# A change to a kernel

A Trainium2 kernel in raw Bass. Each change is traced through the code before it is run; then its result is given, and at the end why.

## The inputs

From the reference program:

~~~python
D_MODEL = 1024
BATCH = 1
SEQ = 256
DEPTH = 1
N_Q_HEADS = 8
N_KV_HEADS = 2
HEAD_DIM = 64
WINDOW = 128
ATTN_BLOCK = WINDOW
ROPE_THETA = 10000.0
MLSTM_HEADS = 4
MLSTM_HEAD_DIM = 128
MLSTM_CHUNK = 64
CONV_WIDTH = 4
D_FF = -(-8 * D_MODEL // (3 * 256)) * 256
NORM_EPS = 1e-6
ATTN_Q_WIDTH = N_Q_HEADS * HEAD_DIM
ATTN_KV_WIDTH = N_KV_HEADS * HEAD_DIM
MLSTM_WIDTH = MLSTM_HEADS * MLSTM_HEAD_DIM
IN_SPLIT_SIZES = (ATTN_Q_WIDTH, ATTN_KV_WIDTH, ATTN_KV_WIDTH,
                  MLSTM_WIDTH, MLSTM_WIDTH, MLSTM_WIDTH, MLSTM_WIDTH,
                  MLSTM_HEADS, MLSTM_HEADS, D_MODEL, D_MODEL)
IN_WIDTH = sum(IN_SPLIT_SIZES)
MIX_A = D_MODEL // 2
MIX_B = D_MODEL - MIX_A
CHUNK = 128
A_GROUPS = 4
A_GROUP_DIM = MIX_A // A_GROUPS
B_HEAD_DIM = 64
B_HEADS = MIX_B // B_HEAD_DIM
LORA_W = 64
LORA_A = 64
LORA_G = 160
RWKV_COLS = 3 * MIX_B + LORA_W + LORA_A + LORA_G
IN_COLS = 2 * MIX_A + RWKV_COLS
ALPHA = (2 * DEPTH) ** 0.25
BETA = (8 * DEPTH) ** -0.25
def setup_inputs(seed=0):
    out = dict(first_inputs(seed))
    for name, value in second_inputs(seed + 1).items():
        if name != "x":
            out[name + "_2"] = value
    return out
def setup_inputs(seed=0):
    import zlib
    import numpy as np
    out = dict(_drawn_inputs(seed))
    spreads = {}
    factors = {'conv_b': 8.0,
     'attn_sinks': 8.0,
     'mlstm_norm_w': 3.187,
     'g_post_ffn': 2.826,
     'emb_ln_b_2': 2.793,
     'b_ada_2': 4.908,
     'sg_ln_g_2': 29.749,
     'sg_ln_b_2': 64.0,
     'b_s_2': 6.971,
     'w_up_2': 8.0,
     'a0_2': 8.0,
     'a_up_2': 2.899,
     'k_k_2': 23.105,
     'k_a_2': 7.474,
     'r_k_2': 2.978,
     'lnx_g_2': 27.967,
     'lnx_b_2': 64.0,
     'ln1_b_2': 2.819,
     'ln2_b_2': 2.906}
    for name, (base, spread) in spreads.items():
        noise = np.random.default_rng([zlib.crc32(name.encode()), seed]).standard_normal(out[name].shape)
        drawn = base * np.exp(spread * noise) if base else spread * noise
        out[name] = __import__('jax').numpy.asarray(drawn.astype(out[name].dtype))
    for name, factor in factors.items():
        out[name] = (out[name] * factor).astype(out[name].dtype)
    return out
~~~

## The kernel

This version passes the check below. Parts that the changes do not touch are left out, as marked.

~~~python
import math
import numpy as np
import concourse.bass as bass
from concourse import mybir
from contextlib import ExitStack
S = 256
D = 1024
P = 128
MT = S // P
KT = D // P
FF = 2816
FT = FF // P
HQ, HG, DH = 8, 2, 64
# ... lines 14 to 22 stand in the diff
GN_EPS = 64e-5
ALPHA = 2 ** 0.25
TWO_PI_1 = 6.28125
# ... lines 26 to 32 left out
for _name, _n in (("ident", 128), ("attn", 256), ("chunk_t", 128), ("ws", 128), ("ar", 128), ("low", 64),
                  ("b8", 64), ("o8", 64), ("o16", 64), ("o32", 64), ("eye2", 64), ("pairs", 128),
# ... lines 35 to 38 left out
def constants():
# ... lines 40 to 62 left out
    put("pairs", p // L == f // L)
# ... lines 64 to 71 left out
ROWS1 = (("g_pre_mix", 8), ("g_pre_ffn", 8), ("conv_w", 32), ("conv_b", 8))
ROWS2 = (("mu_shift_2", 15), ("w0_2", 4), ("a0_2", 4), ("k_k_2", 4), ("k_a_2", 4),
         ("r_k_2", 4), ("lnx_g_2", 4), ("lnx_b_2", 4), ("b_s_2", 4))
def first_rows(rows):
    at, out = 0, {}
    for name, n in rows:
        out[name] = (at, at + n)
        at += n
    return out, at
def stream():
    head = ["c0", "c1", "c2", "c3", "o_if", "qm", "km", "c4", "vm", "c5", "qa", "c6", "kva", "c7", "g0", "c8", "g1",
            "c9", "g2", "g3", "ba0", "ba1", "bm0", "bm1", "wo0", "wo1"]
    first = [x for j in range(FT // 2) for x in ([f"ff{j}"] + ([f"c{10 + j // 2}"] if j % 2 else []))]
    first += [x for i in range(FT // 2) for x in ([f"dA{i}"] + ([f"c{15 + i // 3}"] if i in (1, 4, 7) else []))]
# ... lines 86 to 92 stand in the diff
ITEMS = stream()
def build(nc, A, out):
    fp = mybir.dt.float32
# ... lines 96 to 99 left out
    with ctx:
        sems = {}
        def sem(name):
            if name not in sems:
                sems[name] = ctx.enter_context(nc.semaphore(name))
            return sems[name]
# ... lines 106 to 112 left out
        def rounded(name, at, shape):
            return nc.alloc_sbuf_tensor_at(name, [P] + shape, fr, offset=arena_at + 4 * at)
        hh = rounded("hh", ARENA, [KT, S])
        hl = rounded("hl", ARENA + 2048, [KT, S])
        raw = sb("raw", [P, RAW, SLOT])
        whi = ctx.enter_context(nc.sbuf_tensor("whi", [P, HL, SLOT], fr))
        wlo = ctx.enter_context(nc.sbuf_tensor("wlo", [P, HL, SLOT], fr))
        acc = sb("acc", [P, 2, 512])
        xt = sb("xt", [P, MT, D])
        xn = sb("xn", [P, MT * D])
        bc = sb("bc", [P, 4, D])
        bcs = sb("bcs", [P, 3, 512])
        bsm = sb("bsm", [P, 16])
        gg = sb("gg", [P, D])
        cst = sb("cst", [P, CONST_N])
        vraw = hreg[:, 0:256].rearrange("p (i n) -> p i n", i=2)
        v1, n1 = first_rows(ROWS1)
        v2, n2 = first_rows(ROWS2)
# ... lines 131 to 134 left out
        cc = sb("cc", [P, 2, 8])
# ... lines 136 to 141 left out
        def region(at, n):
            assert at + n <= ARENA, (at, n)
            return arena[:, at:at + n]
# ... lines 145 to 168 left out
        wT = bc[:, 2, :].rearrange("p (h m n) -> p h m n", h=HM, m=MT)
        sw = bc[:, 3, :].rearrange("p (h m n) -> p h m n", h=HM, m=MT)
# ... lines 171 to 177 left out
        ffh, ffl = rounded("ffh", 0, [FT, S]), rounded("ffl", FT * S, [FT, S])
        sil = region(2 * FT * S, 2 * 512).rearrange("p (b n) -> p b n", b=2)
        ffp = region(2 * FT * S + 1024, 2 * 512).rearrange("p (b n) -> p b n", b=2)
# ... lines 181 to 187 left out
        tmp = [take(1024).rearrange("p (j n) -> p j n", j=4) for _ in range(7)]
# ... lines 189 to 194 left out
        xs = bc[:, 2, 512:768].rearrange("p (j n) -> p j n", j=4)
        us = bc[:, 2, 768:1024].rearrange("p (j n) -> p j n", j=4)
# ... lines 197 to 204 left out
        lup = bc[:, 0, 0:512]
        gu0 = bc[:, 0, 512:1024]
        gu1 = bc[:, 1, 0:512]
        wsr = bc[:, 1, 512:1024].rearrange("p (g n) -> p g n", g=4)
        wsT = bc[:, 2, 0:512].rearrange("p (g n) -> p g n", g=4)
        gmT = bc[:, 3, :].rearrange("p (j n) -> p j n", j=4)
# ... lines 211 to 213 left out
        def wsrc(w, r0, nk, c0, n):
            return w[0, r0:r0 + nk * P, c0:c0 + n].rearrange("(k p) n -> p k n", p=P)
        def cut(buf, i, nk, n):
            return buf[:, i, 0:nk * n].rearrange("p (k n) -> p k n", k=nk)
        IN1 = {"o_if": (2304, 520), "qm": (768, 512), "km": (1280, 512), "vm": (1792, 512), "qa": (0, 512),
               "kva": (512, 256), "g0": (2824, 512), "g1": (3336, 512), "g2": (3848, 512), "g3": (4360, 512)}
        IN2 = {"pu": (0, 512), "pv": (512, 512), "r": (1024, 512), "k": (1536, 512), "v": (2048, 512),
               "lora": (2560, 288)}
# ... lines 222 to 269 stand in the diff
        POOL_ITEMS = ["pu", "ff0", "gf0"]
        counts = {"dve": 0, "pool": 0}
        ready = []
        for name, *_ in order:
            who = "pool" if name in POOL_ITEMS else "dve"
            counts[who] += 1
            ready.append((who, counts[who]))
        of_split = {o[6]: b for b, o in enumerate(order) if o[6] is not None}
        def piece_place(a):
# ... lines 279 to 285 left out
                return bank[2 * (a % 2)], a - 1 if a == 17 else 0
            if a in (18, 19):
                return bank[a - 12], 0
# ... lines 289 to 318 stand in the diff
        @block.sync
        def _(sp):
            sp.dma_start(xt[:, :, :], A["x"][0].rearrange("(m p) n -> p m n", p=P)).then_inc(sem("x_in"), 16)
            for b, (_, _, nk, width, parts, _, _) in enumerate(order):
                if b >= RAW:
                    who, count = ready[b - RAW]
                    sp.wait_ge(sem(f"{who}_blocks"), count)
                for src, a, z in parts:
                    sp.dma_start(cut(raw, b % RAW, nk, width)[:, :, a:z], src).then_inc(sem(f"raw{b % RAW}_in"), 16)
# ... lines 328 to 332 left out
        def _(pool):
# ... lines 334 to 341 left out
            def start_piece(a):
                i, c0 = PIECES[a]
                if a >= 2:
                    pool.wait_ge(sem("piece_done"), a - 1)
                pool.memset(acc[:, a % 2, :], 0.0).then_inc(sem("acc_zero"), 1)
                pool.wait_ge(sem("acc_zero"), a + 1)
                pool.dma_start(acc[0:1, a % 2, :], (A["b_ada"], A["b_ada_2"])[i][0:1, c0:c0 + 512])\
                    .then_inc(sem(f"acc{a % 2}_started"), 16)
            def spread(dst, src, s):
                pool.dma_start(dst, src.partition_broadcast(P)).then_inc(s, 16)
            def prepare(name):
                if name[0] == "c" and int(name[1:]) >= 1:
                    a = int(name[1:])
                    for x in ([] if a == 21 else [22, 23] if a == 22 else [a + 1] if a < 23 else []):
                        start_piece(x)
                if name in POOL_ITEMS:
# ... lines 358 to 376 stand in the diff
            pool.dma_start(lup[0:64, :], A["w_up_2"][0]).then_inc(sem("lora_in"), 16)
            pool.dma_start(lup[64:128, :], A["a_up_2"][0]).then_inc(sem("lora_in"), 16)
            pool.dma_start(gu0, A["g_up_2"][0, 0:128, :]).then_inc(sem("lora_in"), 16)
            pool.dma_start(gu1[96:128, :], A["g_up_2"][0, 128:160, :]).then_inc(sem("lora_in"), 16)
            pool.dma_start(wsr, A["w_s_2"][0].rearrange("g t s -> t g s")).then_inc(sem("ws_in"), 16)
            pool.memset(praw[:, :, 0:1], 0.0).then_inc(sem("pads2"), 1)
            pool.wait_ge(sem("h_ready"), 6)
            pool.memset(ms, 0.0).then_inc(sem("pads2"), 1)
            pool.memset(reset, 1.0).then_inc(sem("pads2"), 1)
            pool.wait_ge(sem("pads2"), 3)
            pool.memset(reset.rearrange("p (q n) -> p q n", q=16)[:, :, 0:1], 0.0).then_inc(sem("pads2"), 1)
# ... lines 388 to 397 stand in the diff
            a = A[name]
            if name == "conv_w":
                return a[0].rearrange("j (t p) -> (j t) p", p=P)
            if name == "b_s_2":
                return a[0]
            if name == "r_k_2":
                return a[0].rearrange("(t h) n -> t (h n)", h=2)
            return a[0].rearrange("(t p) -> t p", p=P)
        @block.scalar
        def _(act):
# ... lines 408 to 412 left out
            def item(name):
                pair, _, z = place[name]
                act.wait_ge(sem("blocks_done"), z)
                return bank[2 * (pair % 2)], bank[2 * (pair % 2) + 1]
# ... lines 417 to 435 stand in the diff
                    act.wait_ge(sem(f"raw{b % RAW}_in"), count)
                    if g >= HL:
                        act.wait_ge(sem("blocks_done"), g - HL + 1)
                    act.activation(whi[:, g % HL, 0:nk * width], raw[:, b % RAW, 0:nk * width], ACT.Copy)\
# ... lines 440 to 452 left out
            def branch_gates(n):
                for h, b in enumerate(item(f"g{n}")):
# ... lines 455 to 458 left out
            for m in range(MT):
                act.activation(xn[:, m * D:(m + 1) * D], xt[:, m, :], ACT.Square,
# ... lines 461 to 467 stand in the diff
            split("qm")
            b0, b1 = item("o_if")
            act.activation(osig[:, 0, :], b0[:, :], ACT.Sigmoid).then_inc(sem("osig_ready"), 1)
            freed("o_if", act.activation(osig[:, 1, :], b1[:, :], ACT.Sigmoid))
            split("km")
            act.wait_ge(sem("angles"), 1)
            act.activation(cossin, rsc[:, 1], ACT.Sin).then_inc(sem("cossin_ready"), 1)
            for t0, name, nxt in ((0, "qm", "vm"), (4, "km", None)):
                for h, b in enumerate(item(name)):
# ... lines 477 to 483 left out
                if nxt:
                    split(nxt)
# ... lines 486 to 493 left out
            for m, b in enumerate(item("vm")):
                ins = act.activation(vaug[:, m, :, 0:128], b[:, :].rearrange("p (h n) -> p h n", h=HM), ACT.Copy)
                ins.then_inc(sem("v_ready"), 1) if m == 0 else freed("vm", ins)
            split("qa")
            split("kva")
# ... lines 499 to 507 left out
            split("g0")
# ... lines 509 to 513 left out
            split("g1")
            branch_gates(0)
            split("g2")
            branch_gates(1)
            split("g3")
# ... lines 519 to 533 left out
            split("ba0")
            split("ba1")
# ... lines 536 to 555 left out
            split("bm0")
            split("bm1")
# ... lines 558 to 561 left out
            split("wo0")
            split("wo1")
# ... lines 564 to 574 left out
            split("ff0")
# ... lines 576 to 582 left out
            def feed_forward(letter, down, n):
                for j in range(FT // 2):
                    if j + 1 < FT // 2:
                        split(f"{letter}{j + 1}")
                    g, _ = item(f"{letter}{j}")
                    q = n * (FT // 2) + j
# ... lines 589 to 594 left out
                for i in range(FT // 2):
                    split(f"{down}{i}")
            feed_forward("ff", "dA", 0)
            act.wait_ge(sem("blocks_done"), place["dA10"][2])
# ... lines 599 to 604 left out
            split("pu")
            std(5, 126, 128)
            scale_h(2)
            for name, dst, nxt in (("pu", gu, "pv"), ("pv", gv, "r")):
                split(nxt)
                act.wait_ge(sem("h_ready"), 6)
                for m, b in enumerate(item(name)):
# ... lines 612 to 616 left out
            for t0, name, nxt in ((0, "r", "k"), (4, "k", "v"), (8, "v", "lora")):
                split(nxt)
                for h, b in enumerate(item(name)):
# ... lines 620 to 622 left out
            b0, b1 = item("lora")
            act.activation(praw[:, 12:14, 1:257], b0[:, :].rearrange("p (t n) -> p t n", t=2), ACT.Copy)\
               .then_inc(sem("praw_ready"), 1)
            freed("lora", act.activation(praw[:, 14, 1:257], b1[:, 0:256], ACT.Copy))
# ... lines 627 to 634 left out
            for n, (dst, off) in enumerate(((lw, "w0_2"), (av, "a0_2"))):
# ... lines 636 to 652 left out
            for n, dst in enumerate((btok, ktok, vtok)):
# ... lines 654 to 668 left out
            split("wo2")
# ... lines 670 to 673 left out
            split("wo3")
            split("gf0")
# ... lines 676 to 680 left out
        def _(dve):
# ... lines 682 to 686 left out
            def item(name):
                pair, _, z = place[name]
                dve.wait_ge(sem("blocks_done"), z)
                return bank[2 * (pair % 2)], bank[2 * (pair % 2) + 1]
            def freed(name, ins):
                ins.then_inc(sem(f"pair{place[name][0] % 2}_free"), 1)
# ... lines 693 to 700 stand in the diff
            def rms_rows(n):
                dve.wait_ge(sem("squares"), 2 * n + 2)
# ... lines 703 to 705 left out
            def pair_wait(name):
                dve.wait_ge(sem(f"pair{place[name][0] % 2}_free"), place[name][0] // 2 + 1)
            def collect_piece(a, gpost=None):
                i, c0 = PIECES[a]
                dve.wait_ge(sem("piece_done"), a + 1)
                b0, _ = piece_place(a)
                if a in GATES:
                    dst = gg[:, c0 % 1024:c0 % 1024 + 512]
                    ins = dve.tensor_copy(dst, b0[:, :]) if gpost is None else \
                        TT(dst, b0[:, :], gpost[:, c0 % 1024:c0 % 1024 + 512], ALU.mult)
                else:
                    ins = dve.tensor_copy(modT[:, i, c0 // P:c0 // P + 4], b0[:, 0:4])
                ins.then_inc(sem("piece_used"), 1)
                dve.wait_ge(sem("piece_used"), a + 1)
            def gains(u, g):
                i, c0 = u // 2, (32 if u % 2 else 8)
                sc = modT[:, i, c0:c0 + 8]
# ... lines 723 to 726 left out
            def scale_h(u):
# ... lines 728 to 733 left out
                for n in range(2):
                    t = slice(4 * n, 4 * n + 4)
                    dve.wait_ge(sem("hh_ready"), 2 * u + n + 1)
                    TT(hl[:, t, :], hx[:, t, :], hh[:, t, :].bitcast(fp), ALU.subtract).then_inc(sem("h_ready"), 1)
            prepare("c0")
            for i, (dst, n) in enumerate(((v1T, n1), (v2T, n2))):
# ... lines 740 to 749 left out
            collect_piece(3)
            gains(0, v1T[:, v1["g_pre_mix"][0]:v1["g_pre_mix"][1]])
# ... lines 752 to 758 stand in the diff
            for m in range(MT):
                for f in range(2):
# ... lines 761 to 767 left out
            for piece in (TWO_PI_1, TWO_PI_2, TWO_PI_3):
                a2, r2 = (v.rearrange("p m f c -> p (m f c)") for v in (ang, red))
                step(STT(a2, r2, -piece, a2, ALU.mult, ALU.add))
# ... lines 771 to 777 stand in the diff
            dve.wait_ge(sem("osig_ready"), 1)
            dve.wait_ge(sem(f"pair{place['o_if'][0] % 2}_free"), place["o_if"][0] // 2 + 1)
# ... lines 780 to 791 stand in the diff
                else:
                    dve.wait_ge(sem(f"pair{place[name][0] % 2}_free"), place[name][0] // 2 + 1)
# ... lines 794 to 796 left out
                for j in range(1, 4):
                    step(STT(qk[:, t, :], conv_in[:, t, j:j + 256], w(j), qk[:, t, :], ALU.mult, ALU.add))
# ... lines 799 to 805 stand in the diff
                return rows[0:4, i, :].rearrange("p (c n) -> p c n", c=NCH)
            dve.wait_ge(sem("log_ready"), 1)
# ... lines 808 to 829 left out
            prepare("kva")
# ... lines 831 to 843 left out
            for m, b in enumerate(item("qa")):
# ... lines 845 to 857 left out
                    step(TT(q4[:, g, :, 0, :], fa[:, g, :, 0, :], fb[:, g, :, 1, :], ALU.subtract))
                    step(TT(q4[:, g, :, 1, :], fa[:, g, :, 1, :], fb[:, g, :, 0, :], ALU.add))
# ... lines 860 to 866 stand in the diff
                dve.nop().then_inc(sem("qr_ready"), 1)
                step(dve.tensor_copy(va[:, m, :], b[:, 128:256]))
                dve.nop().then_inc(sem("va_ready"), 1)
            dve.nop().then_inc(sem(f"pair{place['kva'][0] % 2}_free"), 1)
# ... lines 871 to 877 stand in the diff
            step(dve.tensor_copy(st[:, 64:96], bank[7][:, 0:32]))
            step(dve.tensor_copy(st[:, 96:112], bank[7][:, 32:48]))
# ... lines 880 to 884 left out
                            C("chunk_t").unsqueeze(1).to_broadcast([P, MT, P]), ALU.add))
            dve.nop().then_inc(sem("arg_ready"), 1)
# ... lines 887 to 893 stand in the diff
                TT(kw[:, m, :, :], bank[4 + m][:, :].rearrange("p (h n) -> p h n", h=HM), bcast(wk, 128), ALU.mult)\
                    .then_inc(sem("kw_ready"), 1)
# ... lines 896 to 902 left out
            collect_piece(9, bc[:, 0, :])
# ... lines 904 to 916 left out
            sink = bsm[:, 8:16]
# ... lines 918 to 989 left out
            for n in range(4):
                dve.wait_ge(sem(f"pair{place[f'g{n}'][0] % 2}_free"), place[f"g{n}"][0] // 2 + 1)
            prepare("bm0")
            for n in range(2):
                if n:
                    prepare("bm1")
                for h, b in enumerate(item(f"ba{n}")):
# ... lines 997 to 999 left out
                dve.nop().then_inc(sem(f"pair{place[f'ba{n}'][0] % 2}_free"), 1)
            for n in range(2):
                for h, b in enumerate(item(f"bm{n}")):
# ... lines 1003 to 1005 left out
                dve.nop().then_inc(sem(f"pair{place[f'bm{n}'][0] % 2}_free"), 1)
# ... lines 1007 to 1012 left out
            def post_rms(n, banks, free, squares):
# ... lines 1014 to 1026 left out
                for name in free:
                    dve.nop().then_inc(sem(f"pair{place[name][0] % 2}_free"), 1)
# ... lines 1029 to 1034 left out
            dve.wait_ge(sem("std_ready"), 3)
            for m in range(MT):
                TS(xn[:, m * D:(m + 1) * D], xt[:, m, :], st[:, 4 + m:5 + m], None, ALU.mult)\
# ... lines 1038 to 1049 stand in the diff
                    _, up = item(name)
                    dve.wait_ge(sem("sil_ready"), q + 1)
                    if j >= 2:
# ... lines 1053 to 1055 left out
                    dve.nop().then_inc(sem(f"pair{place[name][0] % 2}_free"), 1)
# ... lines 1057 to 1060 left out
                    at = names.index(name) + 1
                    while names[at][0] == "c":
                        a = int(names[at][1:])
                        collect_piece(a, gpost if a in GATES else None)
                        at += 1
                for i in range(FT // 2):
# ... lines 1067 to 1073 stand in the diff
            feed_forward("ff", "dA", 0, 10, bc[:, 1, :])
            dve.wait_ge(sem("blocks_done"), place["dA10"][2])
            post_rms(1, [(bank[4], bank[5]), (bank[6], bank[7])], (), 4)
            def layer_norm(n, g, b):
# ... lines 1078 to 1085 left out
                dve.wait_ge(sem("std_ready"), n)
                for m in range(MT):
                    step(TS(xt[:, m, :], xt[:, m, :], mv[:, m, 0:1], st[:, 126 + m:127 + m], ALU.subtract, ALU.mult))
# ... lines 1089 to 1095 stand in the diff
            scale_h(2)
            prepare("pv")
            dve.wait_ge(sem("ws_turned"), 1)
# ... lines 1099 to 1112 left out
            dve.wait_ge(sem("gstd_ready"), 1)
            for m in range(MT):
                step(TS(gv[:, m, :], gv[:, m, :], mv[:, m, 0:1], st[:, 132 + m:133 + m], ALU.subtract, ALU.mult))
# ... lines 1116 to 1125 stand in the diff
            pair_wait("pu")
            prepare("lora")
            for m in range(MT):
                dve.wait_ge(sem("sg_done"), m + 1)
                for g in range(4):
                    c0 = v2["b_s_2"][0] + g
                    step(STT(gu[:, m, 128 * g:128 * g + 128], bank[4 + m][:, 128 * g:128 * g + 128],
                             v2T[:, c0:c0 + 1], gu[:, m, 128 * g:128 * g + 128], ALU.add, ALU.mult))
# ... lines 1134 to 1150 left out
            for name in ("r", "k", "v", "lora"):
# ... lines 1152 to 1156 left out
            def col(name, j):
                c0 = v2[name][0] + j
                return v2T[:, c0:c0 + 1]
# ... lines 1160 to 1207 left out
            for n, dst in enumerate((gB, gK)):
# ... lines 1209 to 1242 left out
            for lvl, name in enumerate(("o16", "o32", None)):
# ... lines 1244 to 1293 left out
            prepare("wo3")
            w0, w1 = item("wo2"), item("wo3")
            post_ln([(w0[0], w1[0]), (w0[1], w1[1])])
# ... lines 1297 to 1303 stand in the diff
            feed_forward("gf", "dB", 1, 22, None)
            dve.wait_ge(sem("blocks_done"), place["dB10"][2])
            post_ln([(bank[4], bank[5]), (bank[6], bank[7])])
            for m in layer_norm(7, bc[:, 2, :], bc[:, 3, :]):
                dve.nop().then_inc(sem("y_out"), 1)
        @block.tensor
        def _(pe):
            mm = nc.tensor.matmul
            tr = nc.tensor.transpose
            def start_item(name):
                pair, _, _ = place[name]
                if pair >= 2:
                    pe.wait_ge(sem(f"pair{pair % 2}_free"), pair // 2)
                return bank[2 * (pair % 2)], bank[2 * (pair % 2) + 1]
            def weights(g):
                b = of_split[g]
                _, i, nk, width, _, _, _ = order[b]
                who, count = ready[b]
                pe.wait_ge(sem(f"{who}_blocks"), count)
                return i, nk, cut(whi, g % HL, nk, width), cut(wlo, g % HL, nk, width)
            def piece(a):
# ... lines 1325 to 1331 stand in the diff
                else:
                    for t in range(4):
                        last = mm(b0[:, t:t + 1], acc[:, a % 2, t * P:(t + 1) * P], C("ones")[:, 0:1],
                                  start=True, stop=True)
                last.then_inc(sem("piece_done"), 1)
            def tokens_out(name, n, src, extra=None, half_ready=None):
                banks = start_item(name)
                xh, xl = src
                _, g0, g1 = place[name]
# ... lines 1341 to 1347 stand in the diff
                            t = slice(m * P, (m + 1) * P)
                            for k in range(nk):
                                kk_ = nk * i + k
                                first, end = g == g0 and k == 0, g == g1 - 1 and k == nk - 1
                                c = slice(c0, c0 + cn)
                                mm(dsts[m], xh[:, kk_, t], wh[:, k, c], start=first, stop=False)
                                mm(dsts[m], xh[:, kk_, t], wl[:, k, c], start=False, stop=False)
                                last = mm(dsts[m], xl[:, kk_, t], wh[:, k, c], start=False, stop=end)
                    last.then_inc(sem("blocks_done"), 1)
            def features_out(name, cols, src, half_ready=None):
                banks = start_item(name)
                xh, xl = src
                _, g0, g1 = place[name]
# ... lines 1361 to 1367 stand in the diff
                        for k in range(nk):
                            kk_ = nk * i + k
                            first = g == g0 and k == 0 and t == in_bank[0]
                            end = g == g1 - 1 and k == nk - 1 and t == in_bank[-1]
                            c = slice(c0, c0 + P)
                            mm(o, wh[:, k, c], xh[:, kk_, :], start=first, stop=False)
                            mm(o, wh[:, k, c], xl[:, kk_, :], start=False, stop=False)
                            last = mm(o, wl[:, k, c], xh[:, kk_, :], start=False, stop=end)
# ... lines 1376 to 1381 left out
                                  src(m)[:, k * P:(k + 1) * P], ident)
                        if k % 2 and m == MT - 1:
                            last.then_inc(sem("hx_turned"), 1)
# ... lines 1385 to 1393 stand in the diff
                piece(a)
            tokens_out("o_if", 512, modulated, extra=512, half_ready=0)
            features_out("qm", four, modulated)
# ... lines 1397 to 1403 left out
            piece(4)
            tokens_out("vm", 512, modulated)
            piece(5)
            tokens_out("qa", 512, modulated)
            piece(6)
            tokens_out("kva", 256, modulated)
            piece(7)
            pe.wait_ge(sem("rows_exp"), 4)
            for m in range(MT):
                for q, r in enumerate((0, 4, 5, 6)):
# ... lines 1414 to 1424 left out
            piece(8)
# ... lines 1426 to 1441 left out
            pe.wait_ge(sem(f"pair{place['vm'][0] % 2}_free"), place["vm"][0] // 2 + 1)
# ... lines 1443 to 1445 left out
            piece(9)
# ... lines 1447 to 1469 left out
            def scores(m, h, b, at, n):
                g, i = h // 4, h % 4
                half = slice(64 * g, 64 * g + 64)
                return mm(b[:, at:at + n], qT[half, i, m * P:(m + 1) * P], kT[half, S - n if m else 0:S if m else n],
# ... lines 1474 to 1548 left out
            pe.wait_ge(sem("merged_ready"), 2)
            tokens_out("wo0", 512, merged)
# ... lines 1551 to 1568 stand in the diff
                            for c in range(2):
                                o, cs = bank[4 + 2 * m + c][:, :], slice(512 * c, 512 * c + 512)
                                mm(o, ffh[:, t, x], wh[:, k, cs], start=(t == 0), stop=False)
# ... lines 1572 to 1579 stand in the diff
            tokens_out("pv", 512, modulated)
            pe.wait_ge(sem("ws_in"), 16)
# ... lines 1582 to 1585 left out
            piece(18)
            features_out("k", four, modulated)
            piece(19)
            features_out("v", four, modulated)
            features_out("lora", [0, P, 288 - P], modulated)
# ... lines 1591 to 1605 left out
            for n, half in enumerate((slice(0, 64), slice(64, 128))):
# ... lines 1607 to 1639 left out
            for j in range(4):
                last = mm(bank[6 + j // 2][:, 256 * (j % 2):256 * (j % 2) + 256], C("pairs"), dtmp[:, j, :],
# ... lines 1642 to 1651 left out
            for n, src in enumerate((bT, kTt, pm[:, 8:12, :])):
# ... lines 1653 to 1661 left out
            for n, src in enumerate((bT, kTt)):
# ... lines 1663 to 1677 left out
            def product(n, lhsT, rhs, ready):
                for h in range(2):
                    pe.wait_ge(sem("inv_ready"), ready + h)
# ... lines 1681 to 1707 left out
            for c in range(NCH):
                if c:
                    pe.wait_ge(sem("m_ready"), c)
                for q, _, j, r in each(4 * c, 4 * c + 4):
# ... lines 1712 to 1715 left out
                for q, _, j, r in each(4 * c, 4 * c + 4):
# ... lines 1717 to 1719 left out
                if c < NCH - 1:
                    for q, _, j, r in each(4 * c, 4 * c + 4):
# ... lines 1722 to 1726 left out
                for q, _, j, r in each(4 * c, 4 * c + 4):
# ... lines 1728 to 1733 left out
            for j in range(4):
                last = mm(bank[4 + j // 2][:, 256 * (j % 2):256 * (j % 2) + 256], C("pairs"), yT[:, j, :],
# ... lines 1736 to 1742 left out
            piece(20)
            piece(21)
# ... lines 1745 to 1749 left out
_INS = ["x", "c", "positions", "w_ada", "b_ada", "g_pre_mix", "g_post_mix", "w_in", "b_if", "conv_w", "conv_b",
        "attn_sinks", "mlstm_norm_w", "w_branch_attn", "w_branch_mlstm", "w_out", "g_pre_ffn", "g_post_ffn",
        "w_ffn_gate", "w_ffn_up", "w_ffn_down", "c_2", "emb_ln_g_2", "emb_ln_b_2", "w_ada_2", "b_ada_2", "w_in_2",
        "mu_shift_2", "sg_ln_g_2", "sg_ln_b_2", "w_s_2", "b_s_2", "w0_2", "w_up_2", "a0_2", "a_up_2", "g_up_2",
        "k_k_2", "k_a_2", "r_k_2", "lnx_g_2", "lnx_b_2", "w_out_2", "ln1_g_2", "ln1_b_2", "w_ffn_in_2",
        "w_ffn_out_2", "ln2_g_2", "ln2_b_2"]
# ... lines 1756 to 1771 left out
~~~

## The check

Each version is built for the chip and then run in the instruction-level simulator with its race detector on. The run must end, and the outputs must be finite and agree with the reference within bounds. A version can fail by a data race, a semaphore race, a deadlock, NaN or inf, wrong values, a read of memory that it has not written, or a refusal by the build. The simulator fills memory that was never written with NaN and refuses most reads of bytes that still belong to an earlier tile. The race detector takes semaphore waits and drains, with what follows from them, as order. Queue order serves between TensorE's matmuls and transposes, except in the row-tile case below; on another engine it does not order a compute instruction's write after an earlier compute instruction's read, whatever the distance. It also counts as data races, when nothing orders them, two engines on one PSUM bank and 32-partition quadrant, reads included; two matmuls from different row tiles of one tiling mode into one bank and quadrant; and two Pool instructions in which different Q7 cores both read or both write the same 16 partitions, the cores being counted from each operand's start partition. A wait on an engine's compute instruction covers its earlier compute instructions. Most reads of SBUF or PSUM bytes last written under another tensor's name are refused, padding included.

## Change 1, to the kernel above

~~~diff
--- before.py
+++ after.py
@@ -14,9 +14,9 @@
 HM, DM = 4, 128
 L = 64
 NCH = S // L
-SLOT = 4 * 520
-RAW = 3
-HL = 2
+SLOT = 2 * 520
+RAW = 6
+HL = 4
 NEG = -1e30
 EPS = 1e-6
 LN_EPS = 1e-5
@@ -86,7 +86,7 @@
     middle = ["pu", "pv", "r", "c18", "k", "c19", "v", "lora", "c20", "c21", "wo2", "wo3"]
     second = [x for j in range(FT // 2) for x in ([f"gf{j}"] + ([f"c{18 + j}"] if j in (4, 5) else []))]
     second += [f"dB{i}" for i in range(FT // 2)]
-    return [(n, 1 if n[0] in "bd" or n == "kva" else 2) for n in head + first + middle + second]
+    return head + first + middle + second
 PIECES = [(0, 512 * i) for i in (0, 1, 2, 3, 6, 7, 8, 9, 4, 5, 10, 11)] + \
          [(1, 512 * i) for i in (0, 1, 2, 3, 6, 7, 8, 9, 4, 5, 10, 11)]
 GATES = (8, 9, 10, 11, 20, 21, 22, 23)
@@ -222,48 +222,58 @@
         def sources(name):
             if name in IN1 or name in IN2:
                 w, (c0, n) = (A["w_in"], IN1[name]) if name in IN1 else (A["w_in_2"], IN2[name])
-                nk = 8 if name == "kva" else 4
+                nk = 4 if name == "kva" else 2
                 return [(nk, n, [(wsrc(w, P * k, nk, c0, n), 0, n)]) for k in range(0, 8, nk)]
             if name[0] == "c":
                 i, c0 = PIECES[int(name[1:])]
                 w = (A["w_ada"], A["w_ada_2"])[i][0, :, c0:c0 + 512].rearrange("(p k) n -> p k n", k=8)
-                return [(4, 512, [(w[:, k:k + 4, :], 0, 512)]) for k in (0, 4)]
+                return [(2, 512, [(w[:, k:k + 2, :], 0, 512)]) for k in range(0, 8, 2)]
             if name[0] == "b":
                 w = A["w_branch_attn"] if name[1] == "a" else A["w_branch_mlstm"]
-                return [(4, 512, [(wsrc(w, 0, 4, 512 * int(name[2]), 512), 0, 512)])]
+                return [(2, 512, [(wsrc(w, P * k, 2, 512 * int(name[2]), 512), 0, 512)]) for k in (0, 2)]
             if name[:2] == "wo":
                 n = int(name[2])
                 w = (A["w_out"], A["w_out_2"])[n // 2]
-                return [(4, 512, [(wsrc(w, P * k, 4, 512 * (n % 2), 512), 0, 512)]) for k in (0, 4)]
+                return [(2, 512, [(wsrc(w, P * k, 2, 512 * (n % 2), 512), 0, 512)]) for k in range(0, 8, 2)]
             if name[:2] == "ff":
                 c0 = 256 * int(name[2:])
-                return [(4, 512, [(wsrc(A["w_ffn_gate"], P * k, 4, c0, 256), 0, 256),
-                                  (wsrc(A["w_ffn_up"], P * k, 4, c0, 256), 256, 512)]) for k in (0, 4)]
+                return [(2, 512, [(wsrc(A["w_ffn_gate"], P * k, 2, c0, 256), 0, 256),
+                                  (wsrc(A["w_ffn_up"], P * k, 2, c0, 256), 256, 512)]) for k in range(0, 8, 2)]
             if name[:2] == "gf":
                 c0 = 256 * int(name[2:])
-                return [(4, 512, [(wsrc(A["w_ffn_in_2"], P * k, 4, c0, 256), 0, 256),
-                                  (wsrc(A["w_ffn_in_2"], P * k, 4, FF + c0, 256), 256, 512)]) for k in (0, 4)]
+                return [(2, 512, [(wsrc(A["w_ffn_in_2"], P * k, 2, c0, 256), 0, 256),
+                                  (wsrc(A["w_ffn_in_2"], P * k, 2, FF + c0, 256), 256, 512)]) for k in range(0, 8, 2)]
             w = A["w_ffn_down"] if name[1] == "A" else A["w_ffn_out_2"]
-            return [(2, 1024, [(wsrc(w, 2 * P * int(name[2:]), 2, 0, 1024), 0, 1024)])]
+            return [(1, 1024, [(wsrc(w, P * (2 * int(name[2:]) + k), 1, 0, 1024), 0, 1024)]) for k in (0, 1)]
         place, order, split_n, pairs = {}, [], 0, 0
         total = [0] * RAW
-        for name, n in ITEMS:
-            pair = None
+        def with_piece(name):
+            at = ITEMS.index(name) + 1
+            alone = name[0] == "c" or name == "lora" or at == len(ITEMS)
+            return None if alone or ITEMS[at][0] != "c" else ITEMS[at]
+        mixed = [with_piece(name) for name in ITEMS]
+        for name in ITEMS:
+            if name in mixed:
+                continue
+            own = [(name, i, x) for i, x in enumerate(sources(name))]
             if name[0] not in "cd":
-                pair = pairs
+                place[name] = (pairs, split_n, split_n + len(own))
                 pairs += 1
-            blocks = sources(name)
-            assert len(blocks) == n, name
-            first = split_n
-            for i, (nk, width, parts) in enumerate(blocks):
+            elif name[0] == "d":
+                place[name] = (None, split_n, split_n + len(own))
+            blocks = own
+            if with_piece(name):
+                other = [(with_piece(name), i, x) for i, x in enumerate(sources(with_piece(name)))]
+                n = min(len(own), len(other))
+                blocks = [b for two in zip(own, other) for b in two] + own[n:] + other[n:]
+            for what, i, (nk, width, parts) in blocks:
                 b = len(order)
                 total[b % RAW] += 16 * len(parts)
                 split = None
-                if name[0] != "c":
+                if what[0] != "c":
                     split = split_n
                     split_n += 1
-                order.append((name, i, nk, width, parts, total[b % RAW], split))
-            place[name] = (pair, first, split_n)
+                order.append((what, i, nk, width, parts, total[b % RAW], split))
         at_block = {}
         for b, o in enumerate(order):
             at_block.setdefault(o[0], []).append(b)
@@ -289,30 +299,31 @@
             return bank[4 + a % 2], a - 1 if 12 <= a < 15 else 0
         block = ctx.enter_context(nc.Block())
         def prepare_on(eng, me, name):
-            for b in at_block[name]:
-                _, i, nk, width, _, landed, g = order[b]
+            for b in sorted(at_block[name] + at_block.get(with_piece(name), [])):
+                what, i, nk, width, _, landed, g = order[b]
                 who, count = ready[b]
-                assert who == me, (who, me, name)
+                if who != me:
+                    continue
                 if g is not None:
                     eng.wait_ge(sem("hi_ready"), g + 1)
                     eng.tensor_tensor(wlo[:, g % HL, 0:nk * width], raw[:, b % RAW, 0:nk * width],
                                       whi[:, g % HL, 0:nk * width].bitcast(fp), ALU.subtract)\
                        .then_inc(sem(f"{me}_blocks"), 1)
                     continue
-                a = int(name[1:])
+                a = int(what[1:])
                 which = PIECES[a][0]
                 eng.wait_ge(sem(f"raw{b % RAW}_in"), landed)
                 if i == 0:
                     eng.wait_ge(sem(f"acc{a % 2}_started"), 16 * (a // 2 + 1))
-                    eng.wait_ge(sem("c_in"), 32)
+                    eng.wait_ge(sem("small_in"), 48)
                     if a >= 12:
                         eng.wait_ge(sem("cs_ready"), 1)
                 w = cut(raw, b % RAW, nk, width)
-                for k in range(4):
-                    n = 8 * a + 4 * i + k
+                for k in range(nk):
+                    n = 8 * a + nk * i + k
                     if n:
                         eng.wait_ge(sem("sums"), n)
-                    eng.scalar_tensor_tensor(acc[:, a % 2, :], w[:, k, :], cc[:, which, 4 * i + k:4 * i + k + 1],
+                    eng.scalar_tensor_tensor(acc[:, a % 2, :], w[:, k, :], cc[:, which, n % 8:n % 8 + 1],
                                              acc[:, a % 2, :], ALU.mult, ALU.add).then_inc(sem("sums"), 1)
                 eng.wait_ge(sem("sums"), n + 1)
                 eng.nop().then_inc(sem(f"{me}_blocks"), 1)
@@ -358,19 +369,19 @@
                     prepare_on(pool, "pool", name)
             for a in range(2):
                 start_piece(a)
-            spread(bsm[:, 0:8], A["b_if"][0], sem("spread1"))
-            spread(bsm[:, 8:16], A["attn_sinks"][0], sem("spread1"))
-            spread(bcs[:, 0, :], A["mlstm_norm_w"][0], sem("spread1"))
-            spread(bcs[:, 1, :], A["sg_ln_g_2"][0], sem("spread1"))
-            spread(bcs[:, 2, :], A["sg_ln_b_2"][0], sem("spread1"))
-            spread(bc[:, 0, :], A["g_post_mix"][0], sem("spread1"))
-            spread(bc[:, 1, :], A["g_post_ffn"][0], sem("spread1"))
-            names = [x for x, _ in ITEMS]
+            spread(bsm[:, 0:8], A["b_if"][0], sem("spreads"))
+            spread(bsm[:, 8:16], A["attn_sinks"][0], sem("spreads"))
+            spread(bcs[:, 0, :], A["mlstm_norm_w"][0], sem("spreads"))
+            spread(bcs[:, 1, :], A["sg_ln_g_2"][0], sem("spreads"))
+            spread(bcs[:, 2, :], A["sg_ln_b_2"][0], sem("spreads"))
+            spread(bc[:, 0, :], A["g_post_mix"][0], sem("spreads"))
+            spread(bc[:, 1, :], A["g_post_ffn"][0], sem("spreads"))
+            names = ITEMS
             for name in names[:names.index("ff1")]:
                 prepare(name)
             pool.wait_ge(sem("h_ready"), 4)
-            spread(bc[:, 2, :], A["emb_ln_g_2"], sem("spread2"))
-            spread(bc[:, 3, :], A["emb_ln_b_2"], sem("spread2"))
+            spread(bc[:, 2, :], A["emb_ln_g_2"], sem("spreads"))
+            spread(bc[:, 3, :], A["emb_ln_b_2"], sem("spreads"))
             for name in names[names.index("ff1"):names.index("pv")]:
                 prepare(name)
             pool.wait_ge(sem("emb_done"), 2)
@@ -388,10 +399,10 @@
             for name in names[names.index("pv"):names.index("wo2")]:
                 prepare(name)
             pool.wait_ge(sem("yb_ready"), 1)
-            spread(bc[:, 0, :], A["ln1_g_2"][0], sem("spread3"))
-            spread(bc[:, 1, :], A["ln1_b_2"][0], sem("spread3"))
-            spread(bc[:, 2, :], A["ln2_g_2"][0], sem("spread3"))
-            spread(bc[:, 3, :], A["ln2_b_2"][0], sem("spread3"))
+            spread(bc[:, 0, :], A["ln1_g_2"][0], sem("spreads"))
+            spread(bc[:, 1, :], A["ln1_b_2"][0], sem("spreads"))
+            spread(bc[:, 2, :], A["ln2_g_2"][0], sem("spreads"))
+            spread(bc[:, 3, :], A["ln2_b_2"][0], sem("spreads"))
             for name in names[names.index("wo2"):]:
                 prepare(name)
         def flat(name):
@@ -417,19 +428,19 @@
             def freed(name, ins):
                 ins.then_inc(sem(f"pair{place[name][0] % 2}_free"), 1)
             act.dma_start(cst[:, :], A["const"]).then_inc(sem("const_in"), 16)
-            act.dma_start(cc[:, 0, :], A["c"][0].rearrange("(p k) -> p k", k=8)).then_inc(sem("c_in"), 16)
-            act.dma_start(cc[:, 1, :], A["c_2"][0].rearrange("(p k) -> p k", k=8)).then_inc(sem("c_in"), 16)
+            act.dma_start(cc[:, 0, :], A["c"][0].rearrange("(p k) -> p k", k=8)).then_inc(sem("small_in"), 16)
+            act.dma_start(cc[:, 1, :], A["c_2"][0].rearrange("(p k) -> p k", k=8)).then_inc(sem("small_in"), 16)
             act.dma_start(posi[:, :], A["positions"][0].rearrange("(m p) -> p m", p=P),
-                          allow_slow_non_contiguous=True).then_inc(sem("pos_in"), 16)
+                          allow_slow_non_contiguous=True).then_inc(sem("small_in"), 16)
             for i, (tab, where) in enumerate(((ROWS1, v1), (ROWS2, v2))):
                 for name, n in tab:
                     a, b = where[name]
                     if name == "mu_shift_2":
                         act.dma_start(vraw[a:b - 1, i, :], A[name][0, 0:14 * P].rearrange("(t p) -> t p", p=P))\
-                           .then_inc(sem(f"vec{i}_in"), 16)
-                        act.dma_start(vraw[b - 1:b, i, :], A[name][:, 1824 - P:1824]).then_inc(sem(f"vec{i}_in"), 16)
+                           .then_inc(sem("vectors_in"), 16)
+                        act.dma_start(vraw[b - 1:b, i, :], A[name][:, 1824 - P:1824]).then_inc(sem("vectors_in"), 16)
                     else:
-                        act.dma_start(vraw[a:b, i, :], flat(name)).then_inc(sem(f"vec{i}_in"), 16)
+                        act.dma_start(vraw[a:b, i, :], flat(name)).then_inc(sem("vectors_in"), 16)
             def split(name):
                 for b in at_block[name]:
                     _, _, nk, width, _, count, g = order[b]
@@ -461,7 +472,7 @@
                                accum_out=st[:, m:m + 1]).then_inc(sem("squares"), 1)
             act.wait_ge(sem("var_ready"), 1)
             act.activation(st[:, 4:6], st[:, 2:4], ACT.Sqrt).then_inc(sem("std_ready"), 1)
-            act.wait_ge(sem("c_in"), 32)
+            act.wait_ge(sem("small_in"), 48)
             act.activation(cc[:, 1, :], cc[:, 1, :], ACT.Silu).then_inc(sem("cs_ready"), 1)
             scale_h(0)
             split("o_if")
@@ -693,8 +704,7 @@
             def bcast(ap, n):
                 return ap.unsqueeze(len(ap.shape)).to_broadcast(list(ap.shape) + [n])
             def prepare(name):
-                if name not in POOL_ITEMS:
-                    prepare_on(dve, "dve", name)
+                prepare_on(dve, "dve", name)
             TT = dve.tensor_tensor
             TS = dve.tensor_scalar
             STT = dve.scalar_tensor_tensor
@@ -752,7 +762,7 @@
             scale_h(0)
             prepare("o_if")
             prepare("qm")
-            dve.wait_ge(sem("pos_in"), 16)
+            dve.wait_ge(sem("small_in"), 48)
             dve.wait_ge(sem("const_in"), 16)
             step(dve.tensor_copy(st[:, 10:12], posi[:, :]))
             ang, red = rsc[:, 0], rsc[:, 1]
@@ -771,7 +781,7 @@
             step(TS(ang[:, :, 1, :], ang[:, :, 1, :], math.pi / 2, None, ALU.add))
             TS(red, ang, SIN_MAX, -SIN_MAX, ALU.min, ALU.max).then_inc(sem("angles"), 1)
             item("o_if")
-            dve.wait_ge(sem("spread1"), 7 * 16)
+            dve.wait_ge(sem("spreads"), 7 * 16)
             for m in range(MT):
                 TT(st[:, 240 + 8 * m:248 + 8 * m], bank[4 + m][:, 0:8], bsm[:, 0:8], ALU.add)\
                     .then_inc(sem("if_ready"), 1)
@@ -780,12 +790,10 @@
             for m in range(MT):
                 step(TT(osig[:, m, :], osig[:, m, :], bcs[:, 0, :], ALU.mult))
             prepare("km")
-            prepare("c4")
             for t in range(8):
                 if t == 4:
                     prepare("vm")
                     collect_piece(4)
-                    prepare("c5")
                 name = "qm" if t < 4 else "km"
                 if t % 4 < 2:
                     dve.wait_ge(sem("conv_raw"), t // 4 + 1)
@@ -799,7 +807,6 @@
             dve.nop().then_inc(sem("conv_done"), 1)
             prepare("qa")
             collect_piece(5)
-            prepare("c6")
             def row(i):
                 return rows[0:4, i, :]
             def chunked(i):
@@ -860,7 +867,6 @@
                 dve.nop().then_inc(sem("qr_ready"), 1)
             dve.nop().then_inc(sem(f"pair{place['qa'][0] % 2}_free"), 1)
             collect_piece(6)
-            prepare("c7")
             for m, b in enumerate(item("kva")):
                 k4 = kr[:, m, :].rearrange("p (g f c) -> p g f c", g=HG, f=2)
                 step(rotate(b[:, 0:128], HG, m, lambda f: k4[:, :, f, :]))
@@ -871,7 +877,6 @@
             prepare("g0")
             collect_piece(7)
             gains(1, v1T[:, v1["g_pre_ffn"][0]:v1["g_pre_ffn"][1]])
-            prepare("c8")
             dve.wait_ge(sem("silu_done"), 2)
             TS(qk[:, 4:8, :], qk[:, 4:8, :], DM ** -0.5, None, ALU.mult).then_inc(sem("k_scaled"), 1)
             dve.wait_ge(sem("cols_turned"), 1)
@@ -887,7 +892,6 @@
             prepare("g1")
             dve.wait_ge(sem("if_ready"), 2)
             collect_piece(8, bc[:, 0, :])
-            prepare("c9")
             for m in range(MT):
                 dve.wait_ge(sem("kc_turned"), m + 1)
                 wk = st[:, 64 + 16 * m + 4:64 + 16 * m + 8]
@@ -1038,12 +1042,11 @@
                     .then_inc(sem("xn_ready"), 1)
             scale_h(1)
             def feed_forward(letter, down, n, pieces, gpost):
-                names = [x for x, _ in ITEMS]
+                names = ITEMS
                 for j in range(FT // 2):
                     name = f"{letter}{j}"
                     at = names.index(name) + 1
                     while names[at][0] == "c":
-                        prepare(names[at])
                         at += 1
                     prepare(names[at]) if names[at][0] != "d" else None
                     q = n * (FT // 2) + j
@@ -1067,7 +1070,6 @@
                     prepare(f"{down}{i}")
                     if n == 0 and i in (1, 4, 7):
                         a = 15 + i // 3
-                        prepare(f"c{a}")
                         collect_piece(a)
                         if a == 15:
                             gains(2, None)
@@ -1089,7 +1091,7 @@
                     step(TT(xt[:, m, :], xt[:, m, :], g, ALU.mult))
                     step(TT(xt[:, m, :], xt[:, m, :], b, ALU.add))
                     yield m
-            dve.wait_ge(sem("spread2"), 32)
+            dve.wait_ge(sem("spreads"), 9 * 16)
             for m in layer_norm(5, bc[:, 2, :], bc[:, 3, :]):
                 dve.nop().then_inc(sem("emb_done"), 1)
             prepare("pu")
@@ -1116,10 +1118,8 @@
                 step(TT(gv[:, m, :], gv[:, m, :], bcs[:, 1, :], ALU.mult))
                 step(TT(gv[:, m, :], gv[:, m, :], bcs[:, 2, :], ALU.add))
                 dve.nop().then_inc(sem("gv_ready"), 1)
-            prepare("c18")
             prepare("k")
             collect_piece(18)
-            prepare("c19")
             prepare("v")
             collect_piece(19)
             gains(3, None)
@@ -1297,7 +1297,7 @@
             for name in ("wo2", "wo3"):
                 dve.nop().then_inc(sem(f"pair{place[name][0] % 2}_free"), 1)
             prepare("gf0")
-            dve.wait_ge(sem("spread3"), 64)
+            dve.wait_ge(sem("spreads"), 13 * 16)
             for m in layer_norm(6, bc[:, 0, :], bc[:, 1, :]):
                 dve.nop().then_inc(sem("ln1_done"), 1)
             scale_h(3)
@@ -1325,7 +1325,7 @@
                 b0, used = piece_place(a)
                 if used:
                     pe.wait_ge(sem("piece_used"), used)
-                who, count = ready[at_block[f"c{a}"][1]]
+                who, count = ready[at_block[f"c{a}"][-1]]
                 pe.wait_ge(sem(f"{who}_blocks"), count)
                 if a in GATES:
                     last = mm(b0[:, :], C("ones"), acc[:, a % 2, :], start=True, stop=True)
@@ -1341,7 +1341,7 @@
                 for g in range(g0, g1):
                     i, nk, wh, wl = weights(g)
                     if half_ready is not None:
-                        pe.wait_ge(sem("h_ready"), half_ready + i + 1)
+                        pe.wait_ge(sem("h_ready"), half_ready + nk * i // 4 + 1)
                     for dsts, c0, cn in ([([bank[4][:, 0:8], bank[5][:, 0:8]], extra, 8)] if extra else []) + \
                             [([banks[0][:, 0:n], banks[1][:, 0:n]], 0, n)]:
                         for m in range(MT):
@@ -1361,7 +1361,7 @@
                 for g in range(g0, g1):
                     i, nk, wh, wl = weights(g)
                     if half_ready is not None:
-                        pe.wait_ge(sem("h_ready"), half_ready + i + 1)
+                        pe.wait_ge(sem("h_ready"), half_ready + nk * i // 4 + 1)
                     for t, c0 in enumerate(cols):
                         o = banks[t // 2][:, 256 * (t % 2):256 * (t % 2) + 256]
                         in_bank = [x for x in range(len(cols)) if x // 2 == t // 2]
@@ -1385,9 +1385,8 @@
             four = [0, P, 2 * P, 3 * P]
             modulated = (hh, hl)
             pe.wait_ge(sem("const_in"), 16)
-            pe.wait_ge(sem("vec0_in"), 16 * len(ROWS1))
+            pe.wait_ge(sem("vectors_in"), 16 * (len(ROWS1) + len(ROWS2) + 1))
             tr(bank[4][:, 0:n1], vraw[0:n1, 0, :], ident[0:n1, 0:n1]).then_inc(sem("vec_turned"), 1)
-            pe.wait_ge(sem("vec1_in"), 16 * (len(ROWS2) + 1))
             tr(bank[5][:, 0:n2], vraw[0:n2, 1, :], ident[0:n2, 0:n2]).then_inc(sem("vec_turned"), 1)
             turn_h(lambda m: xn[:, m * D:(m + 1) * D], "xn_ready", 0)
             for a in range(4):
@@ -1551,18 +1550,16 @@
             tokens_out("wo1", 512, merged)
             turn_h(lambda m: xn[:, m * D:(m + 1) * D], "xn_ready", 2)
             def feed_forward(letter, down, n):
-                names = [x for x, _ in ITEMS]
+                names = ITEMS
                 for j in range(FT // 2):
                     name = f"{letter}{j}"
                     features_out(name, four, modulated, half_ready=2 + 4 * n if j == 0 else None)
                     if names[names.index(name) + 1][0] == "c":
                         piece(int(names[names.index(name) + 1][1:]))
                 pe.wait_ge(sem("piece_used"), 24 if n else 15)
-                for i in range(FT // 2):
-                    g = place[f"{down}{i}"][1]
-                    _, nk, wh, wl = weights(g)
+                for t in range(FT):
+                    _, nk, wh, wl = weights(place[f"{down}0"][1] + t)
                     for k in range(nk):
-                        t = nk * i + k
                         pe.wait_ge(sem("ff_ready"), n * (FT // 2) + t // 2 + 1)
                         for m in range(MT):
                             x = slice(m * P, (m + 1) * P)
@@ -1572,8 +1569,8 @@
                                 mm(o, ffh[:, t, x], wl[:, k, cs], start=False, stop=False)
                                 last = mm(o, ffl[:, t, x], wh[:, k, cs], start=False, stop=(t == FT - 1))
                     last.then_inc(sem("blocks_done"), 1)
-                    if n == 0 and i in (1, 4, 7):
-                        piece(15 + i // 3)
+                    if n == 0 and t in (3, 9, 15):
+                        piece(15 + t // 6)
             feed_forward("ff", "dA", 0)
             turn_h(lambda m: xt[:, m, :], "emb_done", 0)
             tokens_out("pu", 512, modulated, half_ready=4)
~~~

### Trace

1. Hunks in order.
- Constants: SLOT 2080 to 1040, RAW 3 to 6, HL 2 to 4.
- `stream()` returns bare names.
- `sources` cuts half-size blocks. `order` interleaves an item with its following `c` piece through `with_piece`.
- `prepare_on` walks the merged blocks, skips the other engine's, and uses `n % 8` for the column of `cc`.
- Pool spreads use one semaphore, `spreads`. `c_in` and `pos_in` become `small_in`; `vec0_in` and `vec1_in` become `vectors_in`.
- DVE loses most `prepare("c..")` calls.
- PE: `[-1]` in `piece`, `nk * i // 4` for halves, and the down projection looped over `t` with one `blocks_done` per block.

2. Space and shapes. 3·2080 = 6·1040 elements for `raw`, and 2·2080 = 4·1040 for `whi` and `wlo`: no growth. The widest block is `o_if`, 2·520 = 1040; `kva` has 4·256 = 1024 and `dA` 1·1024. All fit a slot.

3. Is each block's data right? A `c` block i holds k = 2i and 2i+1, with n = 8a+2i+k running 8a..8a+7. Column n%8 matches the slice `w[:, k:k + 2, :]`, and `sums` rises one at a time in piece order. Normal items of four blocks use kk_ = 2i+k, 0..7. `dA` block k of item i is row tile 2i+k = t. Split numbers skip `c` blocks, so `place["dA0"][1] + t` is contiguous for t = 0..21. `start` falls at t=0 and the last `stop` at t=21. Closed.

4. Which pieces are merged? `c0`..`c3` stand alone, as do `c20` and `c21` (after `lora`). Pairs: km/c4, vm/c5, qa/c6, kva/c7, g0/c8, g1/c9, ff1/c10 to ff9/c14, dA1/c15, dA4/c16, dA7/c17, r/c18, k/c19, gf4/c22, gf5/c23. No Pool item (`pu`, `ff0`, `gf0`) has a piece, so `continue` skips only whole Pool items on DVE, and the DVE counts follow `order`. PE runs pieces 15, 16, 17 after t = 3, 9, 15, the last blocks of dA1, dA4, dA7.

5. Half waits: i = 0,1 give `half_ready + 1`; i = 2,3 give `half_ready + 2`. Tiles 0..3 and 4..7 match `scale_h`'s halves. Closed.

6. Merged semaphores. `small_in` gets three DMAs and every wait is 48. `vectors_in` gets 4 + 8 + 2 = 14 and the wait is 16·(4+9+1) = 224. `spreads`: can DMA 8 or 9 fill the wait for 7·16? Pool issues them after `h_ready` 4, which DVE raises in `scale_h(1)`, after its own wait for 112. The last four follow Pool's wait for `emb_done` 2, raised after DVE's wait for 9·16. Every wait is thus a full count of everything issued, as the Trainium skill's page on DMA requires ("only the full 16 means all data landed"). Closed.

7. Slot reuse. SP refills b%6 after `ready[b - 6]`. That follows the subtract, which waited on `hi_ready`, or the piece's nop after `sums`. `raw_in` totals therefore never mix two fills. ACT writes `whi[g%4]` after `blocks_done` g-3, so block g-4 has been consumed. `wlo` follows through `hi_ready`. No race.

8. Does starting a piece earlier deadlock its accumulator? `start_piece(a)` needs `piece_done` a-1, meaning piece a-2 is done. c5 in vm needs piece 3. c6 in qa needs piece 4, collected at t=4. c7 needs 5, collected before kva. c8 needs 6, collected before g0. c9 needs 7, collected. c10 needs 8. c12, prepared at j=4, needs 10, collected at j=1. c15 needs 13. c19 needs 17. c23 needs 21. Each holder precedes the need in DVE order. PE's `used` wait for piece 12 is 11, met by the collection of c10 at j=1. Closed.

9. Does ACT's `split(X)` now depend on DVE's `prepare(X)`? For a four-block X with a piece, the order is X0,c,X1,c,X2,c,X3,c. X3 lies six after X0, so its DMA waits for DVE's subtract of X0. Formerly both blocks of X could be split before DVE reached them. This is a new coupling: DVE must not wait, before `prepare(X)`, for something ACT does after `split(X)`.

10. Cases.
- km: DVE waits for `osig_ready` and the `o_if` pair, both issued before `split("km")`. Fine.
- vm: DVE's t = 0..3 needs `conv_raw` 1 and the qm release, which belong to the item loop before `split(nxt)`.
- qa: the km part precedes it on both sides.
- kva has two blocks; kva1 needs only qa2, so it needs no DVE work in kva.
- g0: g0_3 needs g0_0. DVE reaches `prepare("g0")` after `log_ready`, the rotations and `collect_piece(6)`. Printed waits for later ACT work (`arg_ready` consumers) lie after it. The intermediate lines are left out.
- g1: DVE raises `arg_ready` first, then prepares g1; the printed lines show no wait on `branch_gates(0)`.

11. Feed-forward: ACT does `split(ff j+1)`, then item j and `sil_ready`. DVE does `prepare(ff j+1)`, then waits for `sil_ready` q+1. At j=0 DVE enters `prepare("ff1")` with c10 started by Pool at name c9, before `ff0`. At j=4 and j=8 the same order holds. dA blocks are split and prepared in the same order, and pieces 15..17 need only blocks already prepared. gf4 and gf5 behave likewise; Pool starts 22 and 23 at name `c22`.

12. r and k. ACT runs `split("r")` before it copies item pv into `gv`, and r_3 now needs DVE inside `prepare("r")`. If DVE did its statistics on `gv` first, the two would stop. That call lies in the left-out lines 1099 to 1112, after `ws_turned`, and is not printed, so this stays open. For k, DVE waits for `gstd_ready` first. Had ACT signalled it only after item k, the passing code would already hang, since item k needs `prepare("k")`. The remaining place ahead of ACT's r loop is the left-out lines 612 to 616, ahead of `split("k")`. c18's accumulator was started at c17 and c19's at c18, so neither blocks.

13. Items without pieces: g3_3 needs g2_1, where the old g3_1 needed g2_0. That is the same `prepare` call. ba, bm and dA have doubled counts over doubled depths, so the coupling is unchanged.

14. Weighing. Data, counts, spaces and semaphores close. The riskiest new access is the sixth-later DMA of X3 inside a merged item. The printed orders close it for km, vm and ff, since DVE enters `prepare` before waiting for ACT's later work. A deadlock at r is possible only if unseen lines place the `gv` wait first. No printed line shows a failure, so a pass is forecast.

Verdict before the run: it passes the check (chance of passing: 80 in 100).

### Result

The version passed the check.

## Why change 1 passed

A near version failed with a semaphore race:

~~~text
SemaphoreRace: DVE (I-2025) waits for semaphore $125 small_in >= 48, which can be met by Activation (I-936) (incremented it to 16), Activation (I-937) (incremented it to 32), Activation (I-938) (incremented it to 80) and also by Activation (I-938) (incremented it to 80): on hardware the wait may pass after either.
~~~

From that version to this one:

~~~diff
--- before.py
+++ after.py
@@ -432,5 +432,5 @@
             act.dma_start(cc[:, 1, :], A["c_2"][0].rearrange("(p k) -> p k", k=8)).then_inc(sem("small_in"), 16)
             act.dma_start(posi[:, :], A["positions"][0].rearrange("(m p) -> p m", p=P),
-                          allow_slow_non_contiguous=True).then_inc(sem("small_in"), 48)
+                          allow_slow_non_contiguous=True).then_inc(sem("small_in"), 16)
             for i, (tab, where) in enumerate(((ROWS1, v1), (ROWS2, v2))):
                 for name, n in tab:
~~~

The merged wait on `small_in` was an easy place to break. Two `cc` loads and the `posi` load now share one semaphore, and every wait on it asks for 48: in `prepare_on`, before the Silu of `cc[:, 1, :]`, and before `dve.tensor_copy(st[:, 10:12], posi[:, :])`. With `.then_inc(sem("small_in"), 16)` on each load the total is 16 + 16 + 16 = 48. The wait can pass only when all three have completed, whatever their order.

The near version gave the `posi` load 48, so the total was 80. Its message lists I-936 to 16, I-937 to 32 and I-938 to 80, and says that DVE's wait I-2025 for 48 can be met in more than one way. The posi load's 48 alone reaches the threshold without either `cc` load, and the wait also sits part-way through the increment from 32 to 80. The message points to the rule: two different sets of increments that nothing orders must not be able to meet one wait. The Trainium skill's DMA page gives the hardware reason: DMA completion is not FIFO per issuing engine, a sum over loads in flight can be filled by parts of each, and the sequencer adds the excess above 16. Which printed DVE wait I-2025 is, the message does not say.

The trace in hindsight. The forecast was right. Step 6 decided it for the lines where the near version failed: "`small_in` gets three DMAs and every wait is 48", so the wait equals the whole total. Its other counts hold on recount: 14 vector loads give 224, and `spreads` reaches 112, 144 and 208 with a DVE wait between the groups. Step 14 called the sixth-later load inside a merged item the riskiest; that was a sound doubt, but not where the near version broke. Steps 10 and 12 rested partly on left-out lines, at g0 and at r. The passing run settles both: no deadlock arises there in the simulator.

To carry over. When several DMA loads are moved onto one shared semaphore, sum all their increments and check that each wait equals the total of the increments it counts, with every other increment ordered behind that wait or behind those increments.
